# A change to a kernel

A Trainium2 kernel in raw Bass. Each change is traced through the code before it is run; then its result is given, and at the end why.

## The inputs

From the reference program:

~~~python
D_MODEL = 2048
BATCH = 1
SEQ = 256
DEPTH = 1
CHUNK = 64
QBLOCK = 128
EPS = 1e-6
MLA_HEADS = 8
MLA_NOPE = 128
MLA_ROPE = 64
MLA_V = 128
MLA_QK = MLA_NOPE + MLA_ROPE
Q_LORA = 512
KV_LORA = 256
ROPE_THETA = 10000.0
DSA_HEADS = 8
DSA_HD = 128
IDX_HEADS = 16
IDX_HD = 64
DSA_TOPK = 256
REL_BUCKETS = 32
REL_MAX_DIST = 128
PEER_HEADS = 8
PEER_NKEYS = 128
PEER_EXPERTS = PEER_NKEYS * PEER_NKEYS
PEER_DKEY = 256
PEER_TOPK = 16
MIX_WIDTH = MLA_HEADS * MLA_V + DSA_HEADS * DSA_HD
IN_SPLITS = (Q_LORA, KV_LORA, MLA_ROPE,
             DSA_HEADS * DSA_HD, DSA_HEADS * DSA_HD, DSA_HEADS * DSA_HD,
             IDX_HEADS * IDX_HD, IDX_HD, IDX_HEADS)
IN_WIDTH = sum(IN_SPLITS)
IN_OFFSETS = tuple(int(o) for o in np.cumsum(IN_SPLITS)[:-1])
kernel_name = "hybrid_mla_dsa_peer_block"
_drawn_inputs = setup_inputs
def setup_inputs(seed: int = 0) -> dict:
    key = jax.random.key(seed)
    ks = jax.random.split(key, 20)
    f32 = jnp.float32
    def nrm(k, shape, scale):
        return jax.random.normal(k, shape, f32) * scale
    def gain(k, shape):
        return 1.0 + 0.01 * jax.random.normal(k, shape, f32)
    return {
        "x": nrm(ks[0], (BATCH, SEQ, D_MODEL), 1.0),
        "g_attn": gain(ks[1], (DEPTH, D_MODEL)),
        "w_in": nrm(ks[2], (DEPTH, D_MODEL, IN_WIDTH), D_MODEL ** -0.5),
        "g_cq": gain(ks[3], (DEPTH, Q_LORA)),
        "g_ckv": gain(ks[4], (DEPTH, KV_LORA)),
        "w_uq": nrm(ks[5], (DEPTH, Q_LORA, MLA_HEADS * MLA_QK), Q_LORA ** -0.5),
        "w_ukv": nrm(ks[6], (DEPTH, KV_LORA, MLA_HEADS * (MLA_NOPE + MLA_V)), KV_LORA ** -0.5),
        "g_mla_q": gain(ks[7], (DEPTH, MLA_QK)),
        "g_mla_k": gain(ks[8], (DEPTH, MLA_QK)),
        "g_dsa_q": gain(ks[9], (DEPTH, DSA_HD)),
        "g_dsa_k": gain(ks[10], (DEPTH, DSA_HD)),
        "rel_bias": nrm(ks[11], (REL_BUCKETS, DSA_HEADS), 0.5),
        "w_o": nrm(ks[12], (DEPTH, MIX_WIDTH, D_MODEL), MIX_WIDTH ** -0.5),
        "g_ffn": gain(ks[13], (DEPTH, D_MODEL)),
        "w_pq": nrm(ks[14], (DEPTH, D_MODEL, PEER_HEADS * PEER_DKEY), D_MODEL ** -0.5),
        "sub_keys": nrm(ks[15], (DEPTH, PEER_HEADS, 2, PEER_NKEYS, PEER_DKEY // 2), (PEER_DKEY // 2) ** -0.5),
        "u_tab": nrm(ks[16], (DEPTH, PEER_EXPERTS, D_MODEL), D_MODEL ** -0.5),
        "v_tab": nrm(ks[17], (DEPTH, PEER_EXPERTS, D_MODEL), PEER_HEADS ** -0.5),
    }
def setup_inputs(seed=0):
    import zlib
    import numpy as np
    out = dict(_drawn_inputs(seed))
    spreads = {}
    factors = {'g_cq': 8.0,
     'g_ckv': 7.848,
     'g_mla_q': 8.0,
     'g_mla_k': 8.0,
     'g_dsa_q': 41.918,
     'g_dsa_k': 42.111,
     'g_ffn': 24.16,
     'rel_bias': 6.302}
    for name, (base, spread) in spreads.items():
        noise = np.random.default_rng([zlib.crc32(name.encode()), seed]).standard_normal(out[name].shape)
        drawn = base * np.exp(spread * noise) if base else spread * noise
        out[name] = __import__('jax').numpy.asarray(drawn.astype(out[name].dtype))
    for name, factor in factors.items():
        out[name] = (out[name] * factor).astype(out[name].dtype)
    return out
~~~

## The kernel

This version passes the check below. Parts that the changes do not touch are left out, as marked.

~~~python
import math
from contextlib import ExitStack
import concourse.bass as bass
import numpy as np
from concourse import mybir
def build_block(nc, io):
    F32 = mybir.dt.float32
    F32R = mybir.dt.float32r
    U32 = mybir.dt.uint32
    BF16 = mybir.dt.bfloat16
    ALU = mybir.AluOpType
    ACT = mybir.ActivationFunctionType
    AX = mybir.AxisListType.X
    ds = bass.ds
    P = 128
    SEQ, D = io["x"].shape
    TT = SEQ // P
    KD = D // P
    IN_W = io["w_in"].shape[1]
    QL, CKV, ROPE = 512, 256, 64
    NH, NOPE, HD = 8, 128, 128
# ... lines 22 to 24 left out
    TOPK, NKEY = 16, 128
# ... lines 26 to 35 left out
    UNIT = 1024
# ... lines 37 to 44 left out
    XW = D // NX
# ... lines 46 to 49 left out
    N_DN = SEQ - P
    NRING, NROW = 4, 6
    N_PICK = NH * TOPK
# ... lines 53 to 57 left out
    with ExitStack() as ctx:
        def sb(name, shape, dt=F32):
            return ctx.enter_context(nc.sbuf_tensor(name, shape, dt))
        def sem(name):
            return ctx.enter_context(nc.semaphore(name))
# ... lines 63 to 73 left out
        acts = sb("acts", [P, NKEY * SEQ])
# ... lines 75 to 79 left out
        ident = sb("ident", [P, P])
# ... lines 81 to 87 left out
        ps = ctx.enter_context(nc.psum_tensor("ps", [P, 8, 512], F32))
# ... lines 89 to 112 left out
        xT = region(A_KV, KD * SEQ).rearrange("p (k t) -> p k t", k=KD)
# ... lines 114 to 120 left out
        assert A_TAIL + 1024 <= NKEY * SEQ
# ... lines 122 to 130 left out
        A_HF = NKEY * N_DN
        A_HS = A_HF + KD * N_DN
        A_ACC = A_HS + D
        A_ROW = A_ACC + D
        A_SCORE = A_ROW + 2 * D
        A_LIST = A_SCORE + TT * D
        A_TK = NKEY * SEQ - HOT
        assert A_LIST + 4 * NKEY <= A_TK
        hF = region(A_HF, KD * N_DN).rearrange("p (k t) -> p k t", k=KD)
        hs = region(A_HS, D)
        acc = region(A_ACC, D)
        row = [region(A_ROW + D * i, D) for i in range(2)] + [late[:, (2 + i) * D:(3 + i) * D] for i in range(4)]
        x2 = [acc, region(A_WU, D)]
# ... lines 144 to 147 left out
        subk = region(A_SUBK, 16 * NKEY).rearrange("p (c n) -> p c n", c=16)
        expert_no, used_sum = region(A_LIST, NKEY), region(A_LIST + NKEY, NKEY)
        unit_rows, value_rows = region(A_LIST + 2 * NKEY, NKEY).bitcast(U32), region(A_LIST + 3 * NKEY, N_PICK).bitcast(U32)
        ring = [raw_all[:, 2 * UNIT * i:2 * UNIT * i + 2 * UNIT] for i in range(2)] + [late[:, 2 * UNIT * i:2 * UNIT * i + 2 * UNIT] for i in range(2)]
        first_units = [region(2 * UNIT * i, 2 * UNIT) for i in range(2)]
        idx = sel[:, 0:N_PICK].bitcast(U32)
        w_sp = sel[:, N_PICK:2 * N_PICK]
        a_sel = sel[:, 2 * N_PICK:3 * N_PICK]
        assert A_TK + 1504 <= NKEY * SEQ
        A_ONES = FIRST_G * N_DN
# ... lines 158 to 163 left out
        pair16 = lambda at: region(A_TK + 1280 + at, 32).rearrange("p (f j) -> p f j", f=2)
# ... lines 165 to 167 left out
        hot0 = [at[:, 0:8 * P].rearrange("p (t f n) -> p t f n", t=4, f=2) for at in (hot_a, hot_b)]
        hot1 = [at[:, 8 * P:HOT].rearrange("p (t n) -> p t n", t=4) for at in (hot_a, hot_b)]
        gate_part = [gate_hi[:, :].bitcast(F32), slotT[:, 2, :]]
        assert A_TK <= NKEY * SEQ - HOT
        def gate_sums(par):
            return ps[:, 4 + 2 * par:6 + 2 * par, :].rearrange("p b (t f e) -> p (b t) f e", t=2, f=2)
        acts_c = [region(N_DN * c, N_DN) for c in range(NKEY)]
        acts_e = region(0, NKEY * N_DN).rearrange("p (e t) -> p e t", t=N_DN)
        x_rest, o_rest = region(0, D), region(D, D)
        outT = region(2 * D, KD * N_DN).rearrange("p (k t) -> p k t", k=KD)
# ... lines 178 to 187 left out
        raw_ready = [sem(f"raw_ready{i}") for i in range(NRAW)]
        hi_done, lo_done, piece_used = sem("hi_done"), sem("lo_done"), sem("piece_used")
        xT_in = [sem(f"xT_in{i}") for i in range(KD // 2)]
        x_in = [sem(f"x_in{i}") for i in range(NX)]
        const_in, gain_in, mask_in, wu_in = sem("const_in"), sem("gain_in"), sem("mask_in"), sem("wu_in")
        hot_in, vec_mm, vec_ready, vec_out, bias_in = sem("hot_in"), sem("vec_mm"), sem("vec_ready"), sem("vec_out"), sem("bias_in")
        x_back, subk_in, x2_done, x2_stored, x2_back = sem("x_back"), sem("subk_in"), sem("x2_done"), sem("x2_stored"), sem("x2_back")
        x_sq, x_sum, x_root, rs_ready, diag_done = sem("x_sq"), sem("x_sum"), sem("x_root"), sem("rs_ready"), sem("diag_done")
        xT_mm, hThi_done, hTlo_done = sem("xT_mm"), sem("hThi_done"), sem("hTlo_done")
        proj_done, c_root, cn_done = sem("proj_done"), sem("c_root"), sem("cn_done")
        side_mm, side_done = sem("side_mm"), sem("side_done")
        sq_done, ss_done, h_root, tok_ready, acc_done = sem("sq_done"), sem("ss_done"), sem("h_root"), sem("tok_ready"), sem("acc_done")
        first_hi, first_lo = sem("first_hi"), sem("first_lo")
        logit_mm, logit_done, exp_done, prob_done = sem("logit_mm"), sem("logit_done"), sem("exp_done"), sem("prob_done")
        pT_mm, pT_done, y_mm, yhi_done, ylo_done = sem("pT_mm"), sem("pT_done"), sem("y_mm"), sem("yhi_done"), sem("ylo_done")
        qr_done, score_mm, score_done = sem("qr_done"), sem("score_mm"), sem("score_done")
        head_step, slot_ready, cexp_done, slot_done = sem("head_step"), sem("slot_ready"), sem("cexp_done"), sem("slot_done")
        slotT_mm, slotT_done, ones_set, applied = sem("slotT_mm"), sem("slotT_done"), sem("ones_set"), sem("applied")
        gelu_done, hot_eq, hot_done, gate_mm, low_out, gated = sem("gelu_done"), sem("hot_eq"), sem("hot_done"), sem("gate_mm"), sem("low_out"), sem("gated")
        unit_in = [sem(f"unit_in{i}") for i in range(NRING)]
        first_in = [sem(f"first_in{i}") for i in range(2)]
        value_in = [sem(f"value_in{i}") for i in range(NRING)]
        row_in = [sem(f"row_in{i}") for i in range(NROW)]
        unit_used, row_used = sem("unit_used"), sem("row_used")
# ... lines 212 to 218 stand in the diff
        kv_h = [kv[b].rearrange("p (h d) -> p h d", h=NH) for b in range(TT)]
        qm_h = [qm[b].rearrange("p (h d) -> p h d", h=NH) for b in range(TT)]
        def head_blocks(src, off, g):
            return [src[:, off + 128 * (4 * g + i):off + 128 * (4 * g + i) + 128] for i in range(4)]
        def nope_blocks(src, g):
            return [src[:, 4 * g + i, 0:NOPE] for i in range(4)]
        W_IN_ORDER = [0, 1, 7, 8, 9, 2, 3, 4, 5, 6]
        SLOTS = 8 * (N_IN - 2) + 16
# ... lines 227 to 235 left out
        for b, slots in ((0, (18, 19, 20)), (1, (21, 24, 22))):
            t = slice(b * P, b * P + P)
# ... lines 238 to 242 left out
        for b, slot_no in ((0, 26), (1, 28)):
            t = slice(b * P, b * P + P)
# ... lines 245 to 247 left out
        for b in range(TT):
            t = slice(b * P, b * P + P)
# ... lines 250 to 265 left out
        N_EARLY = sum(g[0] < DOTS_AT for g in groups)
        SIDE_DOT = SIDE_T + N_EARLY
        SIDE_T2 = SIDE_DOT + DOTS
        SIDE_END = SIDE_T2 + len(groups) - N_EARLY
        def side_bank(x):
            return 4 + x % 4
        NT = 4
        def norm_bank(k):
            return 4 + k % NT
# ... lines 275 to 287 stand in the diff
            if g < 2:
# ... lines 289 to 296 stand in the diff
        @block.sync
        def _(sp):
            def load(u, j, src):
                if not (isinstance(u, int) and u < NRAW):
                    sp.wait_ge(lo_done, u * 2 - 2 * (NRAW - 1))
                dst = raw[j % NRAW][:, 0:src.free_size()]
                if len(src.shape) == 3:
                    dst = dst.rearrange("p (k n) -> p k n", k=src.shape[1])
                sp.dma_start(dst, src).then_inc(raw_ready[j % NRAW], 16)
            win = io["w_in"].rearrange("(k p) n -> p k n", p=P)
            for n in range(8):
                k = slice(2 * n, 2 * n + 2)
                if n:
                    sp.dma_start(xT[:, k, :], io["xT"][:, k, :]).then_inc(xT_in[n], 16)
                load(n, n, win[:, k, 0:512])
            sp.dma_start(ident[:, :], io["ident"]).then_inc(const_in, 16)
            sp.dma_start(eps[:, :], io["eps"]).then_inc(const_in, 16)
            for j in range(8):
                load(8 + j, j, win[:, 2 * j:2 * j + 2, 512:1024])
            with sp.Fori(7, N_IN - 1) as n:
                for j in range(8):
                    load(n * 8 + (j - 40), j, win[:, 2 * j:2 * j + 2, ds(n * 512, 512)])
            for j in range(8):
                load(32 + j, j, win[:, 2 * j:2 * j + 2, 512 * (N_IN - 1):IN_W])
            with sp.Fori(2, 7) as n:
                for j in range(8):
                    load(n * 8 + (24 + j), j, win[:, 2 * j:2 * j + 2, ds(n * 512, 512)])
            wo = io["w_o"].rearrange("(k p) n -> p k n", p=P)
            for group in range(2):
                with sp.Fori(0, D // 512) as n:
                    for j in range(4):
                        k = 8 * group + 2 * j
                        load(n * 4 + (B_WO + 16 * group + j), j, wo[:, k:k + 2, ds(n * 512, 512)])
            def u_unit(v):
                return io["u_tab"][ds(v * P, P), :]
            with sp.Fori(0, U_PQ // 8) as i:
                for j in range(4):
                    load(i * 4 + (B_PQ + j), j, io["w_pq"][ds(i * (4 * P) + j * P, P), :])
            sp.wait_ge(piece_used, 2 * B_PQ + 2)
            for j in range(2):
                sp.dma_start(first_units[j], u_unit(j)).then_inc(first_in[j], 16)
            with sp.Fori(U_PQ // 8, U_PQ // 4) as i:
                for j in range(4):
                    load(i * 4 + (B_PQ + j), j, io["w_pq"][ds(i * (4 * P) + j * P, P), :])
            for j in range(2):
                sp.wait_ge(lo_done, 2 * (B_U + 2 * j + 1) - 2 * (NRAW - 1))
                sp.dma_start(ring[j], u_unit(NRING + j)).then_inc(unit_in[j], 16)
            sp.wait_ge(piece_used, 2 * B_U)
            for j in range(2, NRING):
                sp.dma_start(ring[j], u_unit(j)).then_inc(unit_in[j], 16)
            sp.wait_ge(unit_used, 3)
            sp.dma_start(ring[2], u_unit(NRING + 2)).then_inc(unit_in[2], 16)
            with sp.Fori(2, NKEY // NRING) as i:
                for j in range(0, NRING, 2):
                    sp.wait_ge(unit_used, i * NRING + (j + 1 - NRING))
                    sp.dma_start(ring[j], u_unit(i * NRING + j)).then_inc(unit_in[j], 16)
            def v_unit(u):
                sp.wait_ge(unit_used, NKEY + u + 1 - NRING)
                sp.dma_start(ring[u % NRING], io["v_tab"][u * P:u * P + P, :]).then_inc(unit_in[u % NRING], 16)
            for u in (0, 2, *range(NRING, V_FULL)):
                v_unit(u)
            sp.wait_ge(x2_stored, 16)
            for n in range(4):
                sp.wait_ge(unit_used, NKEY + 24 + 16 * n)
                cols = slice(512 * n, 512 * n + 512)
                sp.dma_start(x_rest[:, cols], io["x2_scratch"][:, cols]).then_inc(x2_back, 16)
# ... lines 363 to 369 stand in the diff
            sp.wait_ge(x2_stored, 16)
            sp.wait_ge(vec_out, 16)
        @block.gpsimd
        def _(pool):
            pool.dma_start(acts[0:32, A_BIAS:A_BIAS + 512], io["bucket_hot"]).then_inc(hot_in, 16)
            pool.dma_start(acts[0:32, A_BIAS + 512:A_BIAS + 520], io["rel_bias"]).then_inc(hot_in, 16)
            pool.wait_ge(piece_used, 1)
            pool.dma_start(iota[:, :], io["iota"]).then_inc(mask_in, 16)
            pool.dma_start(early[:, 1280:1408], io["rope_tab"]).then_inc(mask_in, 16)
            pool.dma_start(early[:, 512:1024], io["chunk_mask"]).then_inc(mask_in, 16)
            pool.dma_start(early[:, 1408:1536], io["rope_gain"].to_broadcast([P, 128])).then_inc(mask_in, 16)
            x_cols, x_rows = acts[:, 0:TT * D].rearrange("p (b d) -> p b d", b=TT), io["x"].rearrange("(b p) d -> p b d", p=P)
            for n in range(NX):
                pool.wait_ge(piece_used, 2 * n + 2)
                cols = slice(n * XW, n * XW + XW)
                pool.dma_start(x_cols[:, :, cols], x_rows[:, :, cols]).then_inc(x_in[n], 16)
# ... lines 386 to 391 left out
            pool.dma_start(io["bias_scratch"], acts[0:8, A_VEC:A_VEC + 512].unsqueeze(1).to_broadcast([8, SKEW, 512])).then_inc(vec_out, 16)
            pool.wait_ge(vec_out, 16)
            for b in range(TT):
                for p in range(0, P, SKEW):
                    first = SEQ - 1 - b * P - p
                    src = bass.AP(io["bias_scratch"].tensor, first, [[511, SKEW], [512 * SKEW, NH], [1, SEQ]])
# ... lines 398 to 403 left out
            pool.dma_start(row[1], io["g_row"].to_broadcast([P, D])).then_inc(gain_row_in, 16)
# ... lines 405 to 407 left out
            def gather(r):
                kind, n = ROWS[r]
# ... lines 410 to 417 left out
                if r >= NROW:
                    pool.wait_ge(row_used, r + 1 - NROW)
                if kind == "u":
                    pool.indirect_dma_start(row[r % NROW], None, io["u_rows"], bass.IndirectOffsetOnAxis(ap=idx[:, n:n + 1], axis=0)).then_inc(row_in[r % NROW], 16)
                else:
                    pool.indirect_dma_start(row[r % NROW], None, io["v_tab"], bass.IndirectOffsetOnAxis(ap=value_rows[:, n:n + 1], axis=0),
                                            bounds_check=LAST_ROW, oob_is_err=False).then_inc(row_in[r % NROW], 16)
            def gathers(first, end):
                for r in range(first, end):
                    gather(r)
            gathers(0, NROW)
            pool.wait_ge(score_done, 2 * NH)
            pool.wait_ge(x2_stored, 16)
            pool.memset(region(A_ONES, NKEY * N_DN - A_ONES), 1.0).then_inc(ones_set, 1)
            gathers(NROW, ROWS_U)
            done = ROWS_U
            for u in range(V_FULL, NKEY):
                for k, (first, end) in enumerate(UNIT_GROUPS):
                    if u == first:
                        pool.wait_ge(unit_ready, k + 1)
                pool.wait_ge(unit_used, NKEY + u + 1 - NRING)
                pool.indirect_dma_start(ring[u % NRING], None, io["v_tab"], bass.IndirectOffsetOnAxis(ap=unit_rows[:, u:u + 1], axis=0),
                                        bounds_check=LAST_ROW, oob_is_err=False).then_inc(value_in[u % NRING], 16)
                end = ROWS_U + (len(ROWS) - ROWS_U) * (u + 1 - V_FULL) // (NKEY - V_FULL)
# ... lines 442 to 444 left out
        def _(act):
# ... lines 446 to 451 left out
            def split_hi(u, j, w=PIECE):
                act.wait_ge(raw_ready[j % NRAW], (u - j % NRAW) * (16 // NRAW) + 16)
                for half in range(2):
                    if not (isinstance(u, int) and 2 * u + half < NPART):
                        act.wait_ge(piece_used, u * 2 + (half + 1 - NPART))
                    nc.scalar.activation(whi[(2 * j + half) % NPART][:, 0:w], raw[j % NRAW][:, half * w:half * w + w], ACT.Copy).then_inc(hi_done, 1)
            def norm_square(nth, xs, junk_to, b, n):
# ... lines 459 to 462 left out
                cols = slice(n * XW, n * XW + XW)
                nc.scalar.activation(junk_to[b][:, cols], xs[b][:, cols], ACT.Square, accum_out=ss_part[:, b, n:n + 1]).then_inc(x_sq, 1)
# ... lines 465 to 491 left out
            def exps(j):
                S = P * (JOBS[j][2] + 1)
# ... lines 494 to 499 left out
            def probT_out(j):
                S = P * (JOBS[j][2] + 1)
# ... lines 502 to 504 left out
                nc.scalar.activation(probT[j % 2][:, 0:2 * S], ps[:, 6, 0:2 * S], ACT.Copy).then_inc(pT_done, 1)
            def y_out(j):
# ... lines 507 to 510 left out
                nc.scalar.activation(dst, ps[:, 7, 0:256].rearrange("p (h t) -> p h t", h=2), ACT.Copy).then_inc(yhi_done, 1)
# ... lines 512 to 530 left out
            for s in range(SLOTS):
                split_hi(16 + s, s, width(W_IN_ORDER[s // 8 + 2]) if s < 8 * (N_IN - 2) else PIECE)
                if s in FIRST_AT:
                    for k in range(2 * FIRST_AT.index(s), 2 * FIRST_AT.index(s) + 2):
                        act.wait_ge(piece_used, 16 * (N_IN - 1) + k + 1)
                        nc.scalar.activation(hT_hi[:, k, :], y_first[:, k, :], ACT.Copy).then_inc(first_hi, 1)
# ... lines 537 to 571 left out
                for c in range(2 * (s - 1 - DOTS_AT), 2 * (s - 1 - DOTS_AT) + 2):
                    if 0 <= c < DOTS:
                        S = P * (c // (IH // 2) + 1)
# ... lines 575 to 590 left out
                for j, at in enumerate(JOB_AT):
                    if s == at + 4:
# ... lines 593 to 613 left out
            def queries_out(c):
                act.wait_ge(piece_used, 2 * (B_PQ + PQ_UNITS.index((c, 1))) + 2)
                nc.scalar.activation(qr[:, c, :], ps[:, c % 2, 0:SEQ], ACT.Copy).then_inc(qr_done, 1)
            def scores_out(hp):
                for b in range(TT):
                    g = TT * hp + b
                    act.wait_ge(score_mm, g + 1)
                    nc.scalar.activation(score[b][:, 2 * hp:2 * hp + 2, :], ps[:, 2 + g % 4, 0:2 * P].rearrange("p (c n) -> p c n", c=2),
                                         ACT.Copy, scale=rs_x[:, b:b + 1]).then_inc(score_done, 1)
# ... lines 623 to 634 left out
            def gelu(c):
# ... lines 636 to 641 left out
                nc.scalar.activation(dst, ps[:, c % 4, 0:N_DN], ACT.Gelu).then_inc(gelu_done, 1)
            def hot_scale(g):
                act.wait_ge(hot_eq, g + 1)
                hot = hot0[g % 2]
                for k in range(4):
                    t = 4 * g + k
                    nc.scalar.activation(hot[:, k, 0, :], hot[:, k, 1, :].bitcast(F32), ACT.Copy, scale=gate_part[0][:, t:t + 1]).then_inc(hot_done, 1)
                act.wait_ge(hot_done, 8 * g + 4)
                for k in range(4):
                    t = 4 * g + k
                    nc.scalar.activation(hot[:, k, 1, :], hot[:, k, 1, :].bitcast(F32), ACT.Copy, scale=gate_part[1][:, t:t + 1]).then_inc(hot_done, 1)
            def gate_low_out(g):
# ... lines 654 to 656 left out
                nc.scalar.activation(gate_low[:, :].rearrange("p (t e) -> p t e", t=4), gate_sums(g % 2)[:, :, 1, :], ACT.Copy).then_inc(low_out, 1)
            def row_gelu(h):
                act.wait_ge(row_used, U_LAST[h] + 1)
                cols = slice(TOPK * h, TOPK * h + TOPK)
                nc.scalar.activation(a_sel[:, cols], a_sel[:, cols], ACT.Gelu).then_inc(a_done, 1)
            scale_after = {group_chunk(g) - 1: g for g in range(N_GRP)}
            low_after = {group_chunk(g): g for g in range(N_GRP)}
            def odd_unit(c):
                act.wait_ge(unit_used, c + 1 - NRING)
                src = io["u_tab"] if c < NKEY else io["v_tab"]
                act.dma_start(ring[c % NRING], src[c % NKEY * P:c % NKEY * P + P, :]).then_inc(unit_in[c % NRING], 16)
            for c in range(NKEY):
# ... lines 669 to 681 left out
            def units_used(first, end):
                for u in range(first, end):
                    if u >= V_FULL + 12:
                        act.wait_ge(used_done, u - V_FULL - 11)
                    at = P * (u % 12)
                    nc.scalar.activation(early[:, at:at + P], acts_c[u], ACT.Abs, accum_out=used_sum[:, u:u + 1]).then_inc(used_done, 1)
            act.wait_ge(applied, NKEY - FIRST_G)
            act.wait_ge(gated, N_GRP)
            for first, end in UNIT_GROUPS:
                units_used(first, end)
# ... lines 692 to 701 stand in the diff
            V = nc.vector
            def link(*ins):
                for i in ins:
                    i.then_inc(dve_chain, 1)
                links[0] += len(ins)
                dve.wait_ge(dve_chain, links[0])
            def split_lo(u, j, w=PIECE):
                for half in range(2):
                    split_lo_half(u, j, half, w)
# ... lines 711 to 715 left out
            def norm_sum(nth):
                dve.wait_ge(x_sq, 2 * NX * (nth + 1))
                V.tensor_reduce(ss_x, ss_part, AX, ALU.add).then_inc(x_sum, 1)
# ... lines 719 to 721 left out
            def norm_lo(nth, gain, k):
                dve.wait_ge(hThi_done, nth * KD + k + 1)
                V.scalar_tensor_tensor(hT_lo[:, k, :], norm_chunk(nth, k), gains[:, gain + k:gain + k + 1],
                                       hT_hi[:, k, :].bitcast(F32), ALU.mult, ALU.subtract).then_inc(hTlo_done, 1)
# ... lines 726 to 729 left out
            for u in range(16):
                split_lo(u, u)
                for k in range(2 * u + 2, min(2 * u + 4, KD)):
                    norm_lo(0, G_ATTN, k)
                if u == 9:
                    dve.wait_ge(vec_mm, 1)
                    V.tensor_copy(acts[0:8, A_VEC:A_VEC + 512], ps[0:8, 7, :]).then_inc(vec_ready, 1)
# ... lines 737 to 745 left out
            def rope_products(b):
                q = qm_h[b][:, :, NOPE:QK]
                k = proj[b][:, O_KR:O_KR + ROPE]
                link(V.tensor_tensor(q, q, rope_gain[:, 0, :].unsqueeze(1).to_broadcast([P, NH, ROPE]), ALU.mult),
                     V.tensor_tensor(k, k, rope_gain[:, 1, :], ALU.mult))
                link(*[V.tensor_tensor(tmp[i], q[:, :, part * half:part * half + half],
                                       rope_tab[:, f, b, :].unsqueeze(1).to_broadcast([P, NH, half]), ALU.mult) for i, (part, f) in enumerate(TURNS)])
            def rotated_queries(b):
                qp = qpad.rearrange("p (a r d) -> p a r d", r=2, d=128)
                ops = []
                for r in range(2):
                    t4 = [t.rearrange("p (a r) c -> p a r c", r=2)[:, :, r, :] for t in tmp]
                    ops.append(V.tensor_tensor(qp[:, :, r, r * ROPE:r * ROPE + half], t4[0], t4[1], ALU.subtract))
                    ops.append(V.tensor_tensor(qp[:, :, r, r * ROPE + half:r * ROPE + ROPE], t4[2], t4[3], ALU.add))
                link(*ops)
            def rotated_keys(b):
                k, kt, rot = proj[b][:, O_KR:O_KR + ROPE], rope_tmp[0], rope_tmp[4]
                link(*[V.tensor_tensor(kt[:, i * half:i * half + half], k[:, part * half:part * half + half], rope_tab[:, f, b, :], ALU.mult)
                       for i, (part, f) in enumerate(TURNS)])
                link(V.tensor_tensor(rot[:, 0:half], kt[:, 0:half], kt[:, half:2 * half], ALU.subtract),
                     V.tensor_tensor(rot[:, half:ROPE], kt[:, 2 * half:3 * half], kt[:, 3 * half:4 * half], ALU.add))
                V.tensor_tensor(krot.rearrange("p (h d) -> p h d", h=NH), rot.unsqueeze(1).to_broadcast([P, NH, ROPE]), per_head(b, 1, ROPE), ALU.mult).then_inc(tok_ready, 1)
            def score_keys(c):
                b, pr = c // (IH // 2), c % (IH // 2)
                S = P * (b + 1)
                acc = work[b][:, 0:S]
                dve.wait_ge(side_done, SIDE_DOT + c + 1)
                for r in range(2):
# ... lines 774 to 776 left out
                    if h:
                        ins = V.scalar_tensor_tensor(acc, dot, w, acc, ALU.mult, ALU.add)
                    else:
                        ins = V.tensor_scalar(acc, dot, w, None, ALU.mult)
# ... lines 781 to 790 left out
            def logits(j):
                g, pr, b = JOBS[j]
                S = P * (b + 1)
# ... lines 794 to 797 left out
                for hh in range(2):
                    h = 2 * pr + hh
                    add = bias[b][:, h, 0:S] if g else chunk_mask[:, b, 0:S]
                    ops.append(V.scalar_tensor_tensor(logit[j % 2][:, hh * S:hh * S + S], ps[:, 4 + j % 2, hh * S:hh * S + S],
                                                      rs_h[:, b, 2 * g, h:h + 1], add, ALU.mult, ALU.add))
                link(*ops)
                V.tensor_reduce(j_nmax[:, 2 * j:2 * j + 2], logit[j % 2][:, 0:2 * S].rearrange("p (h s) -> p h s", h=2), AX, ALU.max, negate=True).then_inc(logit_done, 1)
            def normalise(j):
                S = P * (JOBS[j][2] + 1)
# ... lines 807 to 818 left out
            def residual(i):
# ... lines 820 to 825 left out
                for b in range(TT):
                    cols = x2[b][:, n * 512:n * 512 + 512]
                    V.tensor_tensor(cols, ps[:, 2 * (i % 2) + b, :], cols, ALU.add).then_inc(x2_done, 1)
            for s in range(SLOTS):
# ... lines 830 to 834 left out
                if s == 2:
                    dve.wait_ge(c_root, 2)
                    link(V.reciprocal(rs_c, rs_c))
                    for b in range(TT):
                        V.tensor_scalar(proj[b][:, O_CQ:O_CQ + QL], proj[b][:, O_CQ:O_CQ + QL], rs_c[:, b:b + 1], None, ALU.mult).then_inc(cn_done, 1)
                        V.tensor_scalar(proj[b][:, O_CKV:O_CKV + CKV], proj[b][:, O_CKV:O_CKV + CKV], rs_c[:, 2 + b:3 + b], None, ALU.mult).then_inc(cn_done, 1)
                if s == 4:
                    dve.wait_ge(mask_in, 64)
                for b in range(TT):
                    if s == ROOT_AT[b]:
                        dve.wait_ge(sq_done, 16 * (b + 1))
                        V.tensor_scalar(ss_h[:, b, 1, :], ss_h[:, b, 1, :], ss_kr[:, b:b + 1], None, ALU.add).then_inc(ss_done, 1)
                    if s == ROOT_AT[b] + 1:
# ... lines 848 to 851 left out
                        V.tensor_tensor(kn, kn, per_head(b, 1, NOPE), ALU.mult).then_inc(tok_ready, 1)
# ... lines 853 to 880 left out
                if 0 <= turn - 4 * TT < TT:
                    b = turn - 4 * TT
                    S = P * (b + 1)
# ... lines 884 to 891 left out
                if s in (ROOT2_AT, ROOT2_AT + 1):
                    b = s - ROOT2_AT
                    kd = proj[b][:, O_KD:O_VD].rearrange("p (h d) -> p h d", h=NH)
                    V.tensor_tensor(kd, kd, per_head(b, 3, HD), ALU.mult).then_inc(tok_ready, 1)
                for j, at in enumerate(JOB_AT):
                    if s == at + 1:
                        logits(j)
                for j, at in enumerate(JOB_AT):
                    if s == at + 2:
                        normalise(j)
                for j, at in enumerate(JOB_AT):
                    if s == at + 4 and JOBS[j][0]:
# ... lines 904 to 927 left out
            V.tensor_scalar(diag, ident[:, :], rs_x[:, 1:2], None, ALU.mult).then_inc(diag_done, 1)
            for k in range(0, KD, 4):
                V.tensor_tensor(hF[:, k:k + 4, :], hT_hi[:, k:k + 4, P:SEQ].bitcast(F32), hT_lo[:, k:k + 4, P:SEQ].bitcast(F32),
                                ALU.add).then_inc(hF_raw, 1)
# ... lines 932 to 936 left out
            for k in range(0, KD, 4):
                V.tensor_tensor(hF[:, k:k + 4, :], hF[:, k:k + 4, :], rs_row.unsqueeze(1).to_broadcast([P, 4, N_DN]), ALU.mult).then_inc(hF_done, 1)
# ... lines 939 to 943 left out
            def top_k(b, hp, between=lambda: None):
# ... lines 945 to 959 left out
                step(V.tensor_copy(top_i, top_iu),
                     V.tensor_tensor(cand.rearrange("p (i j) -> p i j", i=TOPK), top_v[:, 0, :].unsqueeze(2).to_broadcast([P, TOPK, TOPK]),
                                     top_v[:, 1, :].unsqueeze(1).to_broadcast([P, TOPK, TOPK]), ALU.add))
# ... lines 963 to 979 left out
                step(V.tensor_tensor(pick, pick, top_i.unsqueeze(2).to_broadcast([P, 2, TOPK, TOPK]), ALU.mult))
                between()
                for f in range(2):
                    V.tensor_reduce(slot[:, f, to:to + TOPK], pick[:, f], AX, ALU.add)
                V.tensor_scalar(slot[:, 2, to:to + TOPK], c_v, c_v[:, 0:1], None, ALU.subtract).then_inc(slot_ready, 1)
                dve.wait_ge(slot_ready, i + 1)
            rows_done = [0]
            def next_row(count=1):
                for r in range(rows_done[0], rows_done[0] + count):
                    kind, n = ROWS[r]
                    dve.wait_ge(row_in[r % NROW], 16 * (r // NROW + 1))
                    if kind == "u":
                        V.scalar_tensor_tensor(row[r % NROW], row[r % NROW], 1.0, hs, ALU.mult, ALU.mult,
# ... lines 993 to 999 stand in the diff
                cols = slice(TOPK * h, TOPK * h + TOPK)
                link(V.tensor_tensor(w_sp[:, cols], a_sel[:, cols], w_sp[:, cols], ALU.mult))
                link(V.tensor_scalar(a_sel[:, cols], w_sp[:, cols], 0.0, SKIP, ALU.is_equal, ALU.mult))
                V.tensor_tensor(value_rows[:, cols], a_sel[:, cols], idx[:, cols], ALU.add).then_inc(value_ready, 1)
            def list_units(k):
                first, end = UNIT_GROUPS[k]
                dve.wait_ge(expert_in, 16)
                dve.wait_ge(used_done, end - V_FULL)
                link(V.tensor_scalar(used_sum[:, first:end], used_sum[:, first:end], 0.0, SKIP, ALU.is_equal, ALU.mult))
                V.tensor_tensor(unit_rows[:, first:end], used_sum[:, first:end], expert_no[:, first:end], ALU.add).then_inc(unit_ready, 1)
# ... lines 1010 to 1014 left out
            def row_numbers(h):
                cols = slice(TOPK * h, TOPK * h + TOPK)
                V.scalar_tensor_tensor(idx[:, cols], slot[:, 0, cols], float(NKEY), slot[:, 1, cols], ALU.mult, ALU.add).then_inc(idx_ready, 1)
# ... lines 1018 to 1025 left out
            V.scalar_tensor_tensor(hs, x2[0], rs_x[:, 0:1], row[1], ALU.mult, ALU.mult).then_inc(hs_ready, 1)
# ... lines 1027 to 1043 left out
            def gate(g):
                if g == 0:
                    dve.wait_ge(ones_set, 1)
                    dve.wait_ge(gelu_done, FIRST_G)
# ... lines 1048 to 1053 left out
                link(V.tensor_tensor(low, low, gate_sums(g % 2)[:, :, 0, :], ALU.add))
                V.tensor_tensor(a, a, low, ALU.mult).then_inc(gated, 1)
                gates_made[0] += 1
            def apply(c):
                dve.wait_ge(gelu_done, c + 1)
# ... lines 1059 to 1062 left out
                V.tensor_tensor(acts_c[c], acts_c[c], gelu_buf[c % 2], ALU.mult).then_inc(applied, 1)
# ... lines 1064 to 1066 left out
            link(V.tensor_reduce(gate_sum[:, 0, :], gates, AX, ALU.add))
            link(V.reciprocal(gate_sum[:, 1, :], gate_sum[:, 0, :]))
            V.tensor_tensor(gates, gates, gate_sum[:, 1, :].unsqueeze(2).to_broadcast([P, TT * NH, TOPK]), ALU.mult).then_inc(slot_done, 1)
            dve.wait_ge(slot_done, 1)
            V.tensor_copy(w_sp, slot[:, 2, 0:N_PICK]).then_inc(gsp_ready, 1)
# ... lines 1072 to 1088 left out
            for c in range(FIRST_G + 4, NKEY):
                if c % 2 == 0:
                    if g + 1 < N_GRP:
                        hots(g + 1)
                else:
                    gate(g)
                    g += 1
                apply(c - 1)
                if c % 8 in (1, 4, 6):
                    next_row()
                if c == 102:
                    weigh(0)
# ... lines 1101 to 1106 stand in the diff
            next_row(8)
            list_units(1)
            next_row(14)
            list_units(2)
            for h in range(3, NH):
                next_row(U_LAST[h] + 13 - rows_done[0])
# ... lines 1113 to 1122 stand in the diff
            def norm_transpose(k):
                if k >= NT:
                    pe.wait_ge(hTlo_done, KD + k + 1 - NT)
                for b in range(TT):
                    ins = nc.tensor.transpose(ps[:, norm_bank(k), b * P:b * P + P], x2[b][:, k * P:k * P + P], ident[:, :])
                ins.then_inc(xT_mm, 1)
            def norm_transposes(group):
                pe.wait_ge(x2_done, 2 * (NX + group + 1))
                for k in range(4 * group, 4 * group + 4):
                    norm_transpose(k)
            def tall_unit(u, j, k0, par, w, start, stop):
                for kk in range(2):
# ... lines 1135 to 1137 left out
                    t = [slice(b * P, b * P + P) for b in range(TT)]
                    for b in range(TT):
                        mm(out[b], hT_hi[:, k, t[b]], whi[part][:, 0:w], start=start and kk == 0, stop=False)
                    for b in range(TT):
                        mm(out[b], hT_lo[:, k, t[b]], whi[part][:, 0:w], start=False, stop=False)
                    pe.wait_ge(lo_done, u * 2 + (kk + 1))
                    for b in range(TT):
                        ins = mm(out[b], hT_hi[:, k, t[b]], wlo[part][:, 0:w], start=False, stop=stop and kk == 1)
# ... lines 1146 to 1150 left out
            def up_projection(g):
# ... lines 1152 to 1158 left out
                for k in range(ks):
                    ins = mm(ps[:, bank, :], src[:, k, b * P:b * P + P], w[:, k, :], start=k == 0, stop=k == ks - 1)
                ins.then_inc(side_mm, 1)
            def indexer_dots(c):
                b, pr = c // (IH // 2), c % (IH // 2)
                S = P * (b + 1)
# ... lines 1165 to 1167 left out
                for r in range(2):
                    ins = mm(ps[:, bank, r * S:r * S + S], qiT[:, pr, b * P:b * P + P], kiT[:, r, 0:S], start=True, stop=True)
                ins.then_inc(side_mm, 1)
            def products(j):
                g, pr, b = JOBS[j]
                S = P * (b + 1)
                t = slice(b * P, b * P + P)
# ... lines 1175 to 1178 left out
                for hh in range(2):
                    h = 2 * pr + hh
                    out = ps[:, 4 + j % 2, hh * S:hh * S + S]
                    if g == 0:
                        mm(out, qTn[:, h, t], kTn[:, h, 0:S], start=True, stop=False)
                        ins = mm(out, qTr[:, h, t], kTr[:, pr, 0:S], start=False, stop=True)
                    else:
                        ins = mm(out, qdT[:, h, t], kdT[:, h, 0:S], start=True, stop=True)
                ins.then_inc(logit_mm, 1)
            def prob_transpose(j):
# ... lines 1189 to 1191 left out
                for i in range(2 * (JOBS[j][2] + 1)):
                    ins = nc.tensor.transpose(ps[:, 6, i * P:i * P + P], logit[j % 2][:, i * P:i * P + P], ident[:, :])
                ins.then_inc(pT_mm, 1)
            def values(j):
# ... lines 1196 to 1203 left out
                for hh in range(2):
                    h = 2 * pr + hh
                    for s in range(b + 1):
                        v = proj[s][:, O_VD + h * HD:O_VD + h * HD + HD] if g else kv_h[s][:, h, NOPE:NOPE + HD]
                        i = hh * (b + 1) + s
                        ins = mm(ps[:, 7, hh * P:hh * P + P], v, probT[j % 2][:, i * P:i * P + P], start=s == 0, stop=s == b)
                ins.then_inc(y_mm, 1)
            pe.wait_ge(warm_set, 2)
            for _ in range(5):
                mm(ps[:, 6, 0:256], kpad[:, 0, :], early[:, 1024:1280], start=True, stop=True)
# ... lines 1214 to 1217 left out
            mm(ps[0:8, 7, :], acts[0:32, A_BIAS + 512:A_BIAS + 520], acts[0:32, A_BIAS:A_BIAS + 512], start=True, stop=True).then_inc(vec_mm, 1)
# ... lines 1219 to 1221 left out
            for s in range(SLOTS):
# ... lines 1223 to 1263 left out
                for j, at in enumerate(JOB_AT):
                    if s == at + 2:
                        prob_transpose(j)
                for j, at in enumerate(JOB_AT):
                    if s == at + 3:
# ... lines 1269 to 1276 left out
            def wide_piece(pair, r, half):
# ... lines 1278 to 1281 left out
                for kk in range(4):
                    k = 8 * part + 4 * half + kk
                    w = slice(kk * P, kk * P + P)
                    mm(out, whi[piece % NPART][:, w], hT_hi[:, k, :], start=k == 0, stop=False)
                    mm(out, whi[piece % NPART][:, w], hT_lo[:, k, :], start=False, stop=False)
                pe.wait_ge(lo_done, 2 * B_PQ + piece + 1)
                for kk in range(4):
                    k = 8 * part + 4 * half + kk
                    ins = mm(out, wlo[piece % NPART][:, kk * P:kk * P + P], hT_hi[:, k, :], start=False, stop=k == KD - 1)
                ins.then_inc(piece_used, 1)
            def spread_rs():
                pe.wait_ge(diag_done, 1)
                mm(ps[:, 6, 0:P], ones, diag, start=True, stop=True).then_inc(rs_mm, 1)
            def head_scores(hp):
                pe.wait_ge(qr_done, 2 * hp + 2)
                for b in range(TT):
# ... lines 1298 to 1300 left out
                    for i in range(2):
                        c = 2 * hp + i
                        ins = mm(ps[:, 2 + g % 4, i * P:i * P + P], qr[:, c, b * P:b * P + P], subk[:, c, :], start=True, stop=True)
                    ins.then_inc(score_mm, 1)
            pe.wait_ge(x2_done, 2 * (2 * NX - 1))
            for pair in range(NH):
                for r in range(4):
                    if pair and r < 2:
                        pe.wait_ge(qr_done, 2 * pair + r - 1)
                    for half in range(2):
                        if not pair:
                            pe.wait_ge(hTlo_done, KD + 8 * (r // 2) + 4 * half + 4)
# ... lines 1313 to 1322 left out
            def u_chunk(i, q):
                if not (isinstance(i, int) and i == 0):
                    pe.wait_ge(gelu_done, i * 4 + (q - 3))
# ... lines 1326 to 1332 left out
                unit = first_units[q] if early_unit else ring[q]
                for k in range(KD):
                    ins = mm(ps[:, q, 0:N_DN], unit[:, k * P:k * P + P], hF[:, k, :], start=k == 0, stop=k == KD - 1)
                ins.then_inc(unit_used, 1)
            def slot_transposes():
                pe.wait_ge(slot_done, 1)
                for f in range(3):
                    ins = nc.tensor.transpose(ps[:, 7, f * P:f * P + P], slot[:, f, P:SEQ], ident[:, :])
                ins.then_inc(slotT_mm, 1)
            def gate_group(g, par, first):
                if not first:
                    pe.wait_ge(gated, g - 1)
                pe.wait_ge(hot_done, g * 8 + 8)
                for k in range(4):
                    at = 2 * P * (k % 2)
                    ins = mm(ps[:, 4 + 2 * par + k // 2, at:at + 2 * P], hot1[par][:, k, :], hot0[par][:, k].rearrange("p f n -> p (f n)"), start=True, stop=True)
# ... lines 1349 to 1354 left out
                    u_chunk(i, q)
            slot_transposes()
            for q in range(4):
                u_chunk(FG, q)
                if q >= 2:
                    gate_group(q - 2, q - 2, True)
            with pe.Fori(FG + 1, NKEY // 4) as i:
                for q in range(4):
                    u_chunk(i, q)
# ... lines 1364 to 1373 stand in the diff
                    pe.wait_ge(unit_in[q], i * 16 + (16 * NKEY // NRING + (16 if q >= 2 else 0)))
# ... lines 1375 to 1389 stand in the diff
            pe.wait_ge(applied, NKEY - FIRST_G)
            for q in range(1, 4):
                v_chunk(0, q)
            for i in range(1, V_FULL // NRING):
                for q in range(4):
                    v_chunk(i, q)
            with pe.Fori(V_FULL // NRING, NKEY // 4 - 1) as i:
                for q in range(4):
# ... lines 1398 to 1405 stand in the diff
    nf = np.maximum(n, 1).astype(np.float32)
    large = 8 + (np.log(nf / np.float32(8)) / np.float32(math.log(16)) * np.float32(8)).astype(np.int32)
    return np.where(rel > 0, 16, 0) + np.where(n < 8, n, np.minimum(large, 15))
def shape_constants(seq):
    half, chunk, tiles = 32, 64, seq // 128
    pos = np.arange(seq)
    freqs = np.float32(10000.0) ** (np.float32(-2.0) * np.arange(half, dtype=np.float32) / np.float32(2 * half))
    ang = pos.astype(np.float32)[:, None] * freqs[None, :]
    rope = np.stack([np.cos(ang), np.sin(ang)]).reshape(2, tiles, 128, half).transpose(2, 0, 1, 3).reshape(128, -1)
# ... lines 1415 to 1418 left out
    made = {
        "ident": np.eye(128), "iota": np.tile(np.arange(128), (128, 1)), "eps": np.full((128, 1), 1e-6),
# ... lines 1421 to 1453 left out
~~~

## The check

Each version is built for the chip and then run in the instruction-level simulator with its race detector on. The run must end, and the outputs must be finite and agree with the reference within bounds. A version can fail by a data race, a semaphore race, a deadlock, NaN or inf, wrong values, a read of memory that it has not written, or a refusal by the build. The simulator fills memory that was never written with NaN and refuses most reads of bytes that still belong to an earlier tile.

## Change 1, to the kernel above

~~~diff
--- before.py
+++ after.py
@@ -212,7 +212,7 @@
         hF_done, rs_mm, rs_row_done, hF_raw, gain_row_in, hs_ready, idx_ready = sem("hF_done"), sem("rs_mm"), sem("rs_row_done"), sem("hF_raw"), sem("gain_row_in"), sem("hs_ready"), sem("idx_ready")
         warm_set, gsp_ready, a_done, value_ready = sem("warm_set"), sem("gsp_ready"), sem("a_done"), sem("value_ready")
         expert_in, used_done, unit_ready = sem("expert_in"), sem("used_done"), sem("unit_ready")
-        pair_mm, outT_done, outT_mm = sem("pair_mm"), sem("outT_done"), sem("outT_mm")
+        bank_mm, outT_done, outT_mm = sem("bank_mm"), sem("outT_done"), sem("outT_mm")
         out_ready, out_sent = sem("out_ready"), sem("out_sent")
         dve_chain, act_chain = sem("dve_chain"), sem("act_chain")
         JOBS = [(g, pr, b) for g in range(2) for pr in range(NH // 2) for b in range(TT)]
@@ -275,13 +275,14 @@
         def norm_chunk(nth, k):
             return ps[:, norm_bank(k), 0:SEQ] if nth else xT[:, k, :]
         N_AHEAD = 3
-        U_FIRST = 48
+        U_FIRST = 58
         ROWS = [("u", n) for n in range(U_FIRST)]
         for n in range(U_FIRST, N_PICK):
             ROWS += [("u", n), ("v", n - U_FIRST)]
         ROWS += [("v", n) for n in range(N_PICK - U_FIRST, N_PICK)]
         U_LAST = [ROWS.index(("u", TOPK * h + TOPK - 1)) for h in range(NH)]
         ROWS_U = 58
+        V_ROW = [ROWS.index(("v", n)) for n in (0, N_PICK - 1)]
         WEIGH_AT = {0: 100, 1: 100, 2: 125}
         UNIT_GROUPS = [(V_FULL, 24), (24, 64), (64, NKEY)]
         def group_chunk(g):
@@ -289,8 +290,9 @@
                 return FIRST_G + 2 + g
             return FIRST_G + 2 * g
         PQ_UNITS = [(2 * (u // 4) + u % 2, u // 2 % 2) for u in range(U_PQ)]
-        def pair_bank(p):
-            return (p + 4) % 8
+        def out_bank(b):
+            return ps[:, 4 + b, :]
+        held = ps[:, 0:4, :].rearrange("p b n -> p (b n)")
         block = ctx.enter_context(nc.Block())
         def width(n):
             return LAST_W if isinstance(n, int) and n == N_IN - 1 else 512
@@ -363,7 +365,7 @@
             sp.wait_ge(row_used, 2 * N_PICK)
             sp.dma_start(io["out"][0:P, :], acc).then_inc(out_sent, 16)
             for n in range(4):
-                sp.wait_ge(out_ready, 2 * n + 2)
+                sp.wait_ge(out_ready, n + 1)
                 cols = slice(n * 512, n * 512 + 512)
                 sp.dma_start(io["out"][P:SEQ, cols], o_rest[:, cols]).then_inc(out_sent, 16)
             sp.wait_ge(out_sent, 16 * 5)
@@ -692,10 +694,9 @@
             for h in range(NH):
                 if h not in WEIGH_AT:
                     row_gelu(h)
-            for p in range(KD // 2):
-                act.wait_ge(pair_mm, p + 1)
-                nc.scalar.activation(outT[:, 2 * p:2 * p + 2, :], ps[:, pair_bank(p), 0:2 * N_DN].rearrange("p (k t) -> p k t", k=2),
-                                     ACT.Copy).then_inc(outT_done, 1)
+            for b in range(KD // 4):
+                act.wait_ge(bank_mm, b + 1)
+                nc.scalar.activation(outT[:, 4 * b:4 * b + 4, :], out_bank(b).rearrange("p (k t) -> p k t", k=4), ACT.Copy).then_inc(outT_done, 1)
         @block.vector
         def _(dve):
             links = [0]
@@ -993,7 +994,7 @@
                                                accum_out=a_sel[:, n:n + 1]).then_inc(row_used, 1)
                     else:
                         dve.wait_ge(row_used, r)
-                        V.scalar_tensor_tensor(acc, row[r % NROW], w_sp[:, n:n + 1], acc, ALU.mult, ALU.add).then_inc(row_used, 1)
+                        V.scalar_tensor_tensor(acc if r == V_ROW[1] else held, row[r % NROW], w_sp[:, n:n + 1], acc if r == V_ROW[0] else held, ALU.mult, ALU.add).then_inc(row_used, 1)
                     rows_done[0] += 1
             def weigh(h):
                 dve.wait_ge(a_done, h + 1)
@@ -1101,6 +1102,7 @@
                     weigh(1)
             assert g == N_GRP
             apply(NKEY - 1)
+            dve.wait_ge(gelu_done, NKEY)
             next_row(3)
             list_units(0)
             weigh(2)
@@ -1113,10 +1115,10 @@
                 weigh(h)
             next_row(len(ROWS) - rows_done[0])
             dve.wait_ge(x2_back, 64)
-            for p in range(KD // 2):
-                dve.wait_ge(outT_mm, p + 1)
-                cols = slice(256 * p, 256 * p + 256)
-                V.tensor_tensor(o_rest[:, cols], ps[:, pair_bank(p), 0:256], x_rest[:, cols], ALU.add).then_inc(out_ready, 1)
+            for b in range(KD // 4):
+                dve.wait_ge(outT_mm, b + 1)
+                cols = slice(512 * b, 512 * b + 512)
+                V.tensor_tensor(o_rest[:, cols], out_bank(b), x_rest[:, cols], ALU.add).then_inc(out_ready, 1)
         @block.tensor
         def _(pe):
             mm = nc.tensor.matmul
@@ -1364,10 +1366,10 @@
                     if q % 2 == 0:
                         gate_group(i * 2 + (q // 2 - 2 * FG), q // 2, False)
             pe.wait_ge(gated, N_GRP)
-            def out_transposes(p):
-                pe.wait_ge(outT_done, p + 1)
-                for k in range(2):
-                    ins = nc.tensor.transpose(ps[:, pair_bank(p), P * k:P * k + P], outT[:, 2 * p + k, :], ident[:, :])
+            def out_transposes(b):
+                pe.wait_ge(outT_done, b + 1)
+                for k in range(4):
+                    ins = nc.tensor.transpose(out_bank(b)[:, P * k:P * k + P], outT[:, 4 * b + k, :], ident[:, :])
                 ins.then_inc(outT_mm, 1)
             def v_chunk(i, q, first=False, last=False):
                 if isinstance(i, int) and i < V_FULL // NRING:
@@ -1375,15 +1377,13 @@
                 else:
                     pe.wait_ge(value_in[q], i * 16 + (16 - 16 * (V_FULL // NRING)))
                 for k in range(KD):
-                    if first and k == 8:
-                        pe.wait_ge(gelu_done, NKEY)
-                    at = N_DN * (k % 2)
-                    ins = mm(ps[:, pair_bank(k // 2), at:at + N_DN], ring[q][:, k * P:k * P + P], acts[:, ds(i * (4 * N_DN) + q * N_DN, N_DN)],
-                             start=first and k % 2 == 0, stop=last and k % 2 == 1)
-                    if last and k % 2:
-                        ins.then_inc(pair_mm, 1)
-                        if k >= 5:
-                            out_transposes(k // 2 - 2)
+                    at = N_DN * (k % 4)
+                    ins = mm(out_bank(k // 4)[:, at:at + N_DN], ring[q][:, k * P:k * P + P], acts[:, ds(i * (4 * N_DN) + q * N_DN, N_DN)],
+                             start=first and k % 4 == 0, stop=last and k % 4 == 3)
+                    if last and k % 4 == 3:
+                        ins.then_inc(bank_mm, 1)
+                    if last and k in (7, 11, 15):
+                        out_transposes(k // 4 - 1)
                 if not last:
                     ins.then_inc(unit_used, 1)
             v_chunk(0, 0, first=True)
@@ -1398,8 +1398,7 @@
                     v_chunk(i, q)
             for q in range(4):
                 v_chunk(NKEY // 4 - 1, q, last=q == 3)
-            for p in range(KD // 2 - 2, KD // 2):
-                out_transposes(p)
+            out_transposes(KD // 4 - 1)
     return nc
 def t5_bucket_of_distance(rel):
     n = np.abs(rel)
~~~

### Trace

**Step 1. Hunks in order.**
- Semaphores: `pair_mm` becomes `bank_mm`.
- `U_FIRST` goes from 48 to 58, which alters `ROWS` and `U_LAST`. `V_ROW` is new.
- `pair_bank` is replaced by `out_bank(b)`, PSUM banks 4 to 7. `held` is banks 0 to 3 seen as [128, 2048].
- SP: the threshold on `out_ready` becomes `n + 1`.
- ACT: four copies of 512 columns, each waiting on `bank_mm`.
- DVE rows: the running sum lives in `held`. The first v row reads `acc` and the last writes it.
- DVE: `dve.wait_ge(gelu_done, NKEY)` is added before `next_row(3)`.
- DVE tail: four adds of 512 columns.
- PE: four transposes per bank, v chunks in banks 4 to 7, and the `gelu_done` wait at `k == 8` removed. The closing call becomes `out_transposes(3)`.

**Step 2. New row order.** Rows 0 to 57 are u0 to u57. Row 58 is u58, row 59 is v0, and from there u n is at 2n-58 and v n at 59+2n. u127 is at 196 and v69 at 197. The tail is v70 at 198 up to v127 at 255. The length is 256, so `V_ROW` = [59, 255]. `U_LAST` = 15, 31, 47, 68, 100, 132, 164, 196.

**Step 3. Can a v row touch banks 0 to 3 before the new wait?** The gate groups give FIRST_G: Fori runs from FG+1 to 32 with two groups a trip plus two before it. The 128 tokens in fours make 32 groups, so FG = 16 and FIRST_G = 64. The loop over c from 68 to 127 calls `next_row()` at 68 and 70 and then three times in each of seven blocks, 23 calls. Earlier calls may sit in left-out lines, so let R be the total before the wait. Pool gathers rows 0 to 57 (`gathers(NROW, ROWS_U)`) and then waits for `unit_ready` 1 at u = V_FULL. That comes from `list_units(0)`, which follows R+3 rows on DVE. The version that passes can only end if R+3 <= 58, so R <= 55. Neither R nor `ROWS_U` changes, and row 59 is therefore issued after the wait.

**Step 4. Who else uses banks 0 to 3 by then?** The u chunks write `ps[:, q, 0:N_DN]`, and ACT's `gelu(c)` reads `ps[:, c % 4, 0:N_DN]` and increments `gelu_done`. At 128 every gelu has read its bank, hence every u matmul has completed. Afterwards PE writes only `out_bank`, banks 4 to 7. ACT's `units_used` and `row_gelu` work on SBUF, and its last copies read banks 4 to 7. No engine but DVE is left on banks 0 to 3, so no collision arises.

**Step 5. Is the operand legal?** `scalar_tensor_tensor` takes `row` from SBUF and `held` or `acc` as the other tensor, which is one PSUM tensor input; the [P,1] scalar comes from `w_sp` in SBUF. The Trainium skill's PSUM page allows at most one tensor input from PSUM for VectorE, and its writes there must be 4-byte, which F32 is. The one-bank limit there is on a matmul output. The view over four banks is contiguous, 4 × 2 KiB of the partition, and the skill's advanced page has one instruction read several banks. It is 2048 elements against 2048 in `row` and `acc`.

**Step 6. Chain of values in `held`.** Row 59: output `held`, input `acc`. Row 61 (v1): `held` to `held`. Row 197 (v69), then 198 (v70): the same. Row 255: input `held`, output `acc`. Each v row is preceded by `dve.wait_ge(row_used, r)`, and every row increments `row_used` once, so the previous writer has completed. Row 59 writes all 2048 columns before row 61 reads them. SP sends `acc` after `row_used` reaches 256, which includes row 255. The in-place form is at the same addresses, and a PSUM operand excludes the two-port mode.

**Step 7. Are the weights ready for each v row?** v n needs `weigh(n // 16)`. `weigh(0)` and `weigh(1)` stand in the chunk loop, `weigh(2)` after `next_row(3)`. Before `weigh(3)` the count is U_LAST[3]+13 = 81, last v row 79 = v10. Before `weigh(4)`: 113 rows, v26. Before `weigh(5)`: 145, v42, head 2. Before `weigh(6)`: 177, v58, head 3. Before `weigh(7)`: 209, row 208 = v80, head 5. All are weighed in time. The step to 81 starts at R+25 <= 80, so the count is positive.

**Step 8. Can Pool, ACT and DVE form a cycle?** `row_gelu(3)` waits for `row_used` 69, and DVE reaches 81 before `weigh(3)`. For 4 to 7 the thresholds 101, 133, 165 and 197 lie below 113, 145, 177 and 209. The thresholds for heads 0 to 2 (16, 32, 48) are unchanged, and those rows are u rows in both versions. On Pool each v row stands no earlier than before (59+2n against 49+2n, equal from v80), so a wait for `value_ready` comes no sooner. Pool's gate `row_used, r + 1 - NROW` counts rows whatever their kind. Later u rows come sooner, at 2n-58. Lines 410 to 417, with their idx wait, are left out; head 3 was already inside the first 58 rows. The remaining `row_numbers` calls are not all printed, but nothing printed places them after the rows. The added `gelu_done` wait repeats what `apply(NKEY - 1)` has already waited for.

**Step 9. PE without the `gelu_done` wait.** It protected the old banks 0 to 3 from k = 8. Now chunk 0 writes 4 + k // 4, so banks 4 to 7, after `pe.wait_ge(gated, N_GRP)`. The last gate has by then read `gate_sums`, and ACT's low copies preceded the gates that use them. Chunk 0 of `acts` lies among the gated chunks, and chunks 1 to 3 follow `applied`.

**Step 10. Accumulation flags.** For k = 0, 4, 8 and 12 of the first chunk `start` is true and clears the bits of that bank. k = 1 to 3 have `start` false at columns 128, 256 and 384, find clear bits and overwrite. Middle chunks add. No second start falls in the same bank. The output of k = 3 ends at column 512, inside its bank.

**Step 11. The end of PE.** In the last chunk k = 3 raises `bank_mm` to 1, k = 7 to 2 and then `out_transposes(0)`, k = 11 to 3 and then (1), k = 15 to 4 and then (2), then (3). ACT copies bank b after `bank_mm` b+1, PE waits for `outT_done` b+1 and overwrites the same bank, and DVE reads it after `outT_mm` b+1. Each transpose clears bits only, so the earlier quarter's data stays. Matmuls complete in order, so `outT` (acts 4096 to 6143, chunks 32 to 47) has no reader left when ACT writes it.

**Step 12. Shapes and the output.** `outT[:, 4b:4b+4, :]` is [128, 4, 128] and the bank rearranges to the same. The add takes 512 columns of bank, `x_rest` and `o_rest`, with one PSUM input. `out_ready` reaches 4, and SP waits for 1 to 4. `x2_back` 64 precedes the adds. No printed use of `pair_bank` or `pair_mm` is left.

**Step 13. Weighing.** No fault was found. The riskiest new access is the write of `held` at row 59 over the banks of the u chunks; `dve.wait_ge(gelu_done, NKEY)` closes it, with R <= 55 following from Pool's order. What remains is left-out code around row counts and idx waits. The forecast is a pass.

Verdict before the run: it passes the check (chance of passing: 89 in 100).

### Result

The version passed the check.

## Why change 1 passed

A near version failed with a data race:

~~~text
PsumBankConflict: PSUM bank conflict (core 0): PE WRITE(ps) and the earlier Activation READ(ps) both use PSUM bank 4, partitions 0-31, and nothing orders them: the earlier instruction is Activation instruction #1214 and engine PE is only synchronized with Activation instructions through #1213.
Prior Instruction I-4688 : ACT Activation wait:S[pair_mm]>=1 out=[dt.float32@acts_set+4352:[[32768, 128], [1, 256]]] in=[dt.float32@ps_set+2304:[[4096, 128], [1, 256]], 0, 1, 0] func=ActivationFunctionType.Copy  update:S[outT_done]++1
[cut]
~~~

From that version to this one (the hunks that bear on the fault; 4 others are left out):

~~~diff
--- before.py
+++ after.py
@@ -291,6 +291,6 @@
             return FIRST_G + 2 * g
         PQ_UNITS = [(2 * (u // 4) + u % 2, u // 2 % 2) for u in range(U_PQ)]
-        def pair_out(p):
-            return ps[:, 4 + p // 2, 256 * (p % 2):256 * (p % 2) + 256]
+        def out_bank(b):
+            return ps[:, 4 + b, :]
         held = ps[:, 0:4, :].rearrange("p b n -> p (b n)")
         block = ctx.enter_context(nc.Block())
@@ -695,8 +695,7 @@
                 if h not in WEIGH_AT:
                     row_gelu(h)
-            for p in range(KD // 2):
-                act.wait_ge(pair_mm, p // 2 + 1)
-                nc.scalar.activation(outT[:, 2 * p:2 * p + 2, :], pair_out(p).rearrange("p (k t) -> p k t", k=2),
-                                     ACT.Copy).then_inc(outT_done, 1)
+            for b in range(KD // 4):
+                act.wait_ge(bank_mm, b + 1)
+                nc.scalar.activation(outT[:, 4 * b:4 * b + 4, :], out_bank(b).rearrange("p (k t) -> p k t", k=4), ACT.Copy).then_inc(outT_done, 1)
         @block.vector
         def _(dve):
@@ -1368,8 +1367,8 @@
                         gate_group(i * 2 + (q // 2 - 2 * FG), q // 2, False)
             pe.wait_ge(gated, N_GRP)
-            def out_transposes(p):
-                pe.wait_ge(outT_done, p + 1)
-                for k in range(2):
-                    ins = nc.tensor.transpose(pair_out(p)[:, P * k:P * k + P], outT[:, 2 * p + k, :], ident[:, :])
+            def out_transposes(b):
+                pe.wait_ge(outT_done, b + 1)
+                for k in range(4):
+                    ins = nc.tensor.transpose(out_bank(b)[:, P * k:P * k + P], outT[:, 4 * b + k, :], ident[:, :])
                 ins.then_inc(outT_mm, 1)
             def v_chunk(i, q, first=False, last=False):
@@ -1379,11 +1378,11 @@
                     pe.wait_ge(value_in[q], i * 16 + (16 - 16 * (V_FULL // NRING)))
                 for k in range(KD):
-                    at = N_DN * (k % 2)
-                    ins = mm(pair_out(k // 2)[:, at:at + N_DN], ring[q][:, k * P:k * P + P], acts[:, ds(i * (4 * N_DN) + q * N_DN, N_DN)],
+                    at = N_DN * (k % 4)
+                    ins = mm(out_bank(k // 4)[:, at:at + N_DN], ring[q][:, k * P:k * P + P], acts[:, ds(i * (4 * N_DN) + q * N_DN, N_DN)],
                              start=first and k % 4 == 0, stop=last and k % 4 == 3)
                     if last and k % 4 == 3:
-                        ins.then_inc(pair_mm, 1)
-                    if last and k % 2 and k >= 5:
-                        out_transposes(k // 2 - 2)
+                        ins.then_inc(bank_mm, 1)
+                    if last and k in (7, 11, 15):
+                        out_transposes(k // 4 - 1)
                 if not last:
                     ins.then_inc(unit_used, 1)
~~~

The result rows are summed, copied out and transposed back through the same PSUM banks 4 to 7. That reuse is where the change could most easily break.

Here a bank is handed over whole. The last matmul of a bank raises `bank_mm`. ACT then reads all 512 columns in one activation of `out_bank(b)`. `pe.wait_ge(outT_done, b + 1)` holds the four transposes until that read is complete. DVE's add waits for `outT_mm` b+1, which the fourth transpose raises.

The near version handed over half banks. `pair_out(p)` put pairs 0 and 1 in bank 4, and ACT copied them with two instructions, both after `pair_mm` 1. `out_transposes(0)` waited only for `outT_done` 1, the copy of pair 0. The message names the other copy: its input offset 2304 is 4 × 512 + 256, pair 1, whose read of bank 4 nothing ordered before PE's write. The columns differ, but the bank and partitions 0-31 are the same.

The rule is in the message and in the Trainium skill's PSUM page: two engines on one bank and quadrant must be ordered whatever the columns. In the kernel before the change, `pair_bank(p)` gave every pair its own bank.

`held` is kept apart from the u chunks by DVE's wait for `gelu_done` at `NKEY`. `apply(NKEY - 1)` already makes that wait, and the added line repeats it. A run without that line: not run.

On a chip. No chip run of this version is shown, and a pass in the simulator leaves that open.

The trace in hindsight. The forecast was right. Step 11 decided it: one `outT_done` per whole bank before PE writes that bank, which is exactly what the near version lacked. Recounted, one detail of step 8 is false: the v rows stand at equal places from v79, not v80 (207 in both orders), and 59+2n holds only up to v69, after which v n stands at 128+n. Its conclusion that no v row comes earlier holds. Step 13 credits the added `gelu_done` line with closing the risk, although step 8 had rightly said that it repeats the wait in `apply(NKEY - 1)`. Step 4, with the bound of step 3, closed the other risk: R+3 <= 58 keeps row 59 behind the `gelu_done` wait. Step 3 did not see the earlier `next_row` calls and bounded them from Pool's order. Step 8 left open the left-out idx waits of `gather` and the unprinted `row_numbers` calls; the pass settles those doubts for the simulator only. The step 13 choice of `held` as riskiest is fair, but the half-bank handover was the spot a nearby edit really broke.

To carry over. When several results are packed into one PSUM bank that is read out and then rewritten, check that the writer's wait covers every other engine's read of that whole bank, not only of the columns it overwrites.
